# A change to a kernel

A Trainium2 kernel in Tile. Each change is traced through the code before it is run; then its result is given, and at the end why.

## The inputs

From the reference program:

~~~python
D_MODEL = 1024
BATCH = 1
SEQ = 1024
DEPTH = 1
CTX_LEN = 256
GRID_W = 64
EPS = 1e-6
ATT_HEADS = 8
ATT_KV_HEADS = 2
ATT_GROUP = ATT_HEADS // ATT_KV_HEADS
ATT_HEAD_DIM = 64
WINDOW = 128
ATT_BLOCK = 128
ROPE_BASE = 10000.0
ROPE_AXIS_DIM = ATT_HEAD_DIM // 2
ML_HEADS = 4
ML_V_DIM = 128
ML_QK_DIM = 64
ML_CHUNK = 64
ML_CONV = 3
ATT_WIDTH = ATT_HEADS * ATT_HEAD_DIM
ATT_KV_WIDTH = ATT_KV_HEADS * ATT_HEAD_DIM
ML_WIDTH = ML_HEADS * ML_V_DIM
ML_QK_WIDTH = ML_HEADS * ML_QK_DIM
ML_GATES = 4 * ML_HEADS
MIX_WIDTH = ATT_WIDTH + ML_WIDTH
FFN_HIDDEN = -(-8 * D_MODEL // (3 * 256)) * 256
COLS = (ATT_WIDTH, ATT_KV_WIDTH, ATT_KV_WIDTH, ML_QK_WIDTH, ML_QK_WIDTH, ML_WIDTH, ML_WIDTH, ML_GATES)
IN_WIDTH = sum(COLS)
SPLIT_AT = tuple(sum(COLS[:i + 1]) for i in range(len(COLS) - 1))
kernel_name = 'hymba_style_mlstm_swa_sandwich_adaln_block'
_drawn_inputs = setup_inputs
def setup_inputs(seed: int = 0) -> dict:
    key = jax.random.key(seed)
    ks = jax.random.split(key, 20)
    nrm = lambda k, shape, s: jax.random.normal(k, shape, jnp.float32) * s
    fgt = jnp.linspace(3.0, 6.0, ML_HEADS, dtype=jnp.float32)
    zh = jnp.zeros((ML_HEADS,), jnp.float32)
    gate_base = jnp.concatenate([zh, fgt, zh, fgt])
    return {
        'x': nrm(ks[0], (BATCH, SEQ, D_MODEL), 1.0),
        'c': nrm(ks[1], (BATCH, D_MODEL), 1.0),
        'ctx': nrm(ks[2], (BATCH, CTX_LEN, D_MODEL), 1.0),
        'c_ctx': nrm(ks[3], (D_MODEL,), 1.0),
        'w_ada': nrm(ks[4], (DEPTH, D_MODEL, 6 * D_MODEL), 0.5 * D_MODEL ** -0.5),
        'b_ada': nrm(ks[5], (DEPTH, 6 * D_MODEL), 0.02),
        'g_pre_mix': 1.0 + nrm(ks[6], (DEPTH, D_MODEL), 0.05),
        'w_in': nrm(ks[7], (DEPTH, D_MODEL, IN_WIDTH), D_MODEL ** -0.5),
        'w_conv_qk': nrm(ks[8], (DEPTH, ML_CONV, 2 * ML_QK_WIDTH), ML_CONV ** -0.5),
        'b_gates': gate_base[None, :] + nrm(ks[9], (DEPTH, ML_GATES), 0.1),
        'attn_sink': nrm(ks[10], (DEPTH, ATT_HEADS), 0.5),
        'g_mlstm_out': 1.0 + nrm(ks[11], (DEPTH, ML_WIDTH), 0.05),
        'w_out': nrm(ks[12], (DEPTH, MIX_WIDTH, D_MODEL), MIX_WIDTH ** -0.5),
        'g_post_mix': 1.0 + nrm(ks[13], (DEPTH, D_MODEL), 0.05),
        'g_pre_ffn': 1.0 + nrm(ks[14], (DEPTH, D_MODEL), 0.05),
        'w_ffn_in': nrm(ks[15], (DEPTH, D_MODEL, 2 * FFN_HIDDEN), D_MODEL ** -0.5),
        'w_ffn_out': nrm(ks[16], (DEPTH, FFN_HIDDEN, D_MODEL), FFN_HIDDEN ** -0.5),
        'g_post_ffn': 1.0 + nrm(ks[17], (DEPTH, D_MODEL), 0.05),
    }
def setup_inputs(seed=0):
    import zlib
    import numpy as np
    out = dict(_drawn_inputs(seed))
    spreads = {}
    factors = {'g_pre_mix': 2.849,
     'attn_sink': 64.0,
     'g_mlstm_out': 4.108,
     'g_post_mix': 3.656,
     'g_pre_ffn': 2.853,
     'g_post_ffn': 3.802}
    for name, (base, spread) in spreads.items():
        noise = np.random.default_rng([zlib.crc32(name.encode()), seed]).standard_normal(out[name].shape)
        drawn = base * np.exp(spread * noise) if base else spread * noise
        out[name] = __import__('jax').numpy.asarray(drawn.astype(out[name].dtype))
    for name, factor in factors.items():
        out[name] = (out[name] * factor).astype(out[name].dtype)
    return out
~~~

## The kernel

This version passes the check below. Parts that the changes do not touch are left out, as marked.

~~~python
from contextlib import ExitStack
import numpy as np
import concourse.bacc as bacc
import concourse.bass as bass
import concourse.tile as tile
from concourse import mybir
from concourse.bass_utils import run_bass_kernel_spmd
F32 = mybir.dt.float32
F32R = mybir.dt.float32r
AF = mybir.ActivationFunctionType
ALU = mybir.AluOpType
PSUM = bass.MemoryType.PSUM
ADD, SUB, MUL, MAX, MIN = ALU.add, ALU.subtract, ALU.mult, ALU.max, ALU.min
P = 128
D = 1024
KT = D // P
S = 1024
NT = S // P
L = 256
NC_ = L // P
H = 2816
HT = H // P
# ... lines 23 to 26 left out
CID, CUP, CLO, CSEL, CIND = 0, 128, 256, 384, 512
# ... lines 28 to 33 left out
def body(tc, x, ctx, vecs, bcv, bada, gqm, gqf, wada, ws1, ws2, wt, wout, wfi, wfo,
# ... lines 35 to 37 left out
    dma = nc.sync.dma_start
    def open_pool(name, bufs=1, side="left", space=None):
        kw = dict(name=name, bufs=bufs, reuse_waits="tile")
        if space is not None:
            kw["space"] = space
        else:
            kw["side"] = side
        p = tc.tile_pool(**kw)
        return p, p.__enter__()
    def close(p):
        p[0].__exit__(None, None, None)
    def split(hi, lo, raw):
        act.copy(hi, raw)
        dve.tensor_tensor(lo, raw, hi.bitcast(F32), SUB)
# ... lines 52 to 55 left out
    def mm3(ps, a, b, first, last, more=False):
        kw = dict(skip_group_check=more)
        pe.matmul(ps, a[0], b[0], start=first, stop=False, **kw)
        pe.matmul(ps, a[0], b[1], start=False, stop=False, **kw)
        pe.matmul(ps, a[1], b[0], start=False, stop=last, **kw)
    def bcast(ap_row, n=P):
        return ap_row.broadcast_to([n, ap_row.shape[-1]])
    def hcast(t, n=4, w=P):
        return t.rearrange("p (h o) -> p h o", o=1).broadcast_to([t.shape[0], n, w])
# ... lines 65 to 71 left out
    ones = c.tile([P, P], F32, name="ones")
    mF = c.tile([P, P], F32, name="mF")
    mB = c.tile([P, P], F32, name="mB")
    csil = c.tile([P, KT, 2], F32, name="csil")
    st = c.tile([P, 64], F32, name="st")
    scol = c.tile([P, 2, KT], F32, name="scol")
    hcol = c.tile([P, 2, KT], F32, name="hcol")
    sfc = c.tile([P, KT], F32, name="sfc")
    hfc = c.tile([P, KT], F32, name="hfc")
# ... lines 81 to 84 left out
    ident = cst[:, CID:CID + P]
# ... lines 86 to 91 left out
    gtm_d = tc.dram_tile([1, D], F32, name="gtm_d")
    rp = open_pool("R")
    def R(k, name, shape, dt=F32):
        t = rp[1].tile([P, RW], dt, name=name, tag=f"r{k}")
        n = int(np.prod(shape))
        v = t[:, 0:n]
        if len(shape) == 2:
            v = v.rearrange("p (a b) -> p a b", b=shape[1])
        elif len(shape) == 3:
            v = v.rearrange("p (a b c) -> p a b c", b=shape[1], c=shape[2])
        elif len(shape) == 4:
            v = v.rearrange("p (a b c d) -> p a b c d", b=shape[1], c=shape[2], d=shape[3])
        return v
# ... lines 105 to 116 left out
    hl = [htp[1].tile([P, 4, S], F32R, name=f"hl{i}") for i in range(2)]
# ... lines 118 to 124 left out
    a_d = tc.dram_tile([P, P], F32, name="a_d")
# ... lines 126 to 138 left out
    def rms_r(dst, ss):
        act.activation(dst, ss, AF.Sqrt, bias=epst, scale=1.0 / D)
        dve.reciprocal(dst, dst)
    def prep_a(i):
        j = i - NT
        xt = xts[i] = R(4 + i % 4, f"xt{i}", (D,))
# ... lines 145 to 150 left out
        xt = xts.pop(i)
        q, j = (0, i) if i < NT else (1, i - NT)
        hs, ls = (hh, hl) if i < NT else (ch, cl)
        tok = slice(j * P, (j + 1) * P)
        rw = hraw.pop(i)
        for b in range(2):
            pt = pa.tile([P, 4, P], F32, name="pt", tag="tp", bufs=2)
# ... lines 158 to 169 left out
        for kt in range(KT):
# ... lines 171 to 173 left out
                wh, wl = (w2_tile(p, kt // 2 % 2, f"wa{p}{sec}_{kt}")[:, 0:D] for p in "hl")
# ... lines 175 to 194 left out
        for kt in range(KT):
# ... lines 196 to 214 left out
        sl = slice((i - NT) * P, (i - NT + 1) * P)
        return ch[b][:, k, sl], cl[b][:, k, sl]
    def slab(i, n, wh, wl):
        ps = pa.tile([P, 512], F32, name="slab", tag="mm", bufs=4)
        for kt in range(KT):
# ... lines 220 to 225 left out
        ps = slab(i, 272, w1h, w1l)
# ... lines 227 to 253 left out
    def gates():
# ... lines 255 to 264 left out
        act.activation(tm, tm, AF.Ln, bias=one)
# ... lines 266 to 278 left out
        src = v[0]
        dve.tensor_copy(src[64:128, 0:128], u[64:128])
        for k in range(7):
            sh = 1 << k
            dst = cm[64:128] if k == 6 else v[(k + 1) % 2][64:128, 0:128]
            dve.tensor_tensor(dst, src[64:128, 0:128], src[64:128, sh:128 + sh], MAX)
            src = v[(k + 1) % 2]
# ... lines 286 to 302 left out
        act.activation(dc, c1, AF.Exp, bias=mc)
# ... lines 304 to 306 left out
        act.activation(win, aa, AF.Exp, bias=mc)
# ... lines 308 to 310 left out
        pt = pa.tile([P, 3, P], F32, name="pgt", tag="gx", bufs=2)
# ... lines 312 to 320 left out
    def rows_of(n, d):
        s_ = n + 2 if d == 0 else 9 - n
# ... lines 323 to 325 left out
    def ml_weights(n):
        wt_ = R(6 + n % 3, f"w{n}", (2, 4, P))
        for d in range(2):
            s_, r0 = rows_of(n, d)
# ... lines 330 to 337 left out
        ps = slab(i, 384, w2h, w2l)
# ... lines 339 to 368 left out
        ps = [pa.tile([P, 512], F32, name=f"t{j}_{i}", tag="mm", bufs=4) for i in range(3 if with_ctx else 2)]
        for kt in range(KT):
# ... lines 371 to 382 left out
    def conv(ps, w, dsts, scale):
        for seg, d in enumerate(dsts):
            n = L if seg else S
            rw = q2.tile([P, S + 2], F32, name="cr", tag="cr")
# ... lines 387 to 401 left out
    def rope(ps, dst, scale):
        a = q2.tile([P, S + 2], F32, name="ra", tag="cr")
        b = R(15, "rb", (S,))
        for i in range(2):
            sl = slice(i * 512, (i + 1) * 512)
# ... lines 407 to 411 left out
    acc = {}
# ... lines 413 to 422 left out
    def ada_rest2(sec):
        a = acc[sec]
        if sec == 2:
            gr = T(1, "gr")[0:1]
            dma(gr, gqm)
            for i in range(2):
                sl = slice(i * 512, (i + 1) * 512)
# ... lines 430 to 434 left out
        ps = pa.tile([P, KT], F32, name=f"ar{sec}", tag="gx", bufs=2)
        for kt in range(KT):
# ... lines 437 to 455 left out
    def state_step(d, s_):
# ... lines 457 to 461 left out
        kp = kps[d]
# ... lines 463 to 477 left out
    qds, qhl, prs, wo = {}, {}, {}, {}
# ... lines 479 to 490 left out
    def ml_queries(d, j):
        t = qpp[1].tile([P, NT, P], F32, name=f"qb{d}{j}", tag="qb", bufs=2)
        for hb in range(2):
            r = d * 64 + 8 + 2 * j + hb
            src = w_d[r:r + 29:4, :].rearrange("(o m) t -> o m t", o=1).broadcast_to([64, NT, P])
# ... lines 496 to 503 left out
    for j, name in enumerate(TILES):
# ... lines 505 to 508 left out
        ps = tproj(j, name in ("mk0", "mk1", "ak"))
# ... lines 510 to 514 left out
        elif name == "ak":
            kr, ks = R(6, "kr", (S,)), R(7, "ks", (S,))
# ... lines 517 to 519 left out
            th = T(0, "kth")
            for a, b, w, dst in ((kr, ks, S, slice(0, S)), (kc[:, 0:L], kc[:, L:2 * L], L, slice(S, S + L))):
# ... lines 522 to 524 left out
                for g in range(2):
                    act.copy(k2[g][0:64, dst], (b if g else a)[0:64])
                    lo = (a if g else b)[64:P]
# ... lines 528 to 542 left out
        if name == "aq3":
            close(p2)
            aqp = open_pool("attq")
# ... lines 546 to 551 left out
            pool.tensor_scalar(nsk, nsk, -1.0, 1.0, MUL, MUL)
# ... lines 553 to 555 left out
            qpp = open_pool("qb")
# ... lines 557 to 559 left out
        if 0 <= j - 3 < 9:
            s_ = j - 3
            if s_ >= 1 and s_ % 2 == 1:
                k = (s_ - 1) // 2
                cst_[k] = R(k, f"cs{k}", (2, 2, 2, 129))
            for d in range(2):
                state_step(d, s_)
    close(qpp)
    close(htp)
    close(psA)
# ... lines 570 to 576 stand in the diff
        return pb.tile([P, 4, P], F32, name="pt", tag="pt", bufs=3)
    wts, qps, hss = {}, {}, {}
    def ml_load(n):
        wts[n] = R((10, 12, 14)[n % 3], f"wl{n}", (2, 4, P))
        dma(wts[n].rearrange("p d h t -> p (d h t)"), w_dr[n])
        qps[n] = R((13, 15)[n % 2], f"qp{n}", (2, 2, P))
        for d in range(2):
            m = 7 - n if d else n
            dma(qps[n][:, d], q_dr[d, :, :, m * P:(m + 1) * P].rearrange("j p t -> p j t"))
        t = R((9, 11)[n % 2], f"hs{n}", (2, 4, P))
        dma(t[:, 1], so_d[:, :, n * P:(n + 1) * P].rearrange("h p t -> p h t"))
        hss[n] = t[:, 0], t[:, 1]
    def ml_scores(n):
        cols = slice(n * P, (n + 1) * P)
        wt_ = wts[n]
        pS = pb.tile([P, 1024], F32, name="s", tag="s", bufs=2)
        for j in range(2):
            for hb in range(2):
                r = slice(hb * 64, hb * 64 + 64)
                pe.matmul(pS[:, hb * 512 + j * P:hb * 512 + (j + 1) * P], mk[j][r, cols], mq[j][r, cols],
                          start=True, stop=True)
        for d in range(2):
            for hb in range(2):
                w = wt_[:, d, hb::2]
                dve.tensor_tensor(w, w, pS[:, hb * 512:hb * 512 + 2 * P].rearrange("p (j t) -> p j t", j=2), MUL)
    def ml_values(n, d, hb):
        wt_, qp_, hs = wts[n], qps[n], hss[n][0]
        s_, r0 = rows_of(n, d)
# ... lines 605 to 613 left out
        dve.scalar_tensor_tensor(dn, den, -1.0, dn, MUL, MAX)
        dve.reciprocal(dn, dn)
        for j in range(2):
            t = hs[:, 2 * j + hb]
            if d == 0:
                act.activation(t, pv[:, j, 0:128], AF.Copy, scale=dn[:, j:j + 1])
            else:
                dve.scalar_tensor_tensor(t, pv[:, j, 0:128], dn[:, j:j + 1], t, MUL, ADD)
    def ml_norm(n):
        hs = hss[n][0]
        sq = qa.tile([P, 4], F32, name="sq", tag="sq", bufs=2)
        for h in range(4):
            junk = qa.tile([P, P], mybir.dt.bfloat16, name="junk", tag="junk")
            act.activation(junk, hs[:, h], AF.Square, accum_out=sq[:, h:h + 1])
        act.activation(sq, sq, AF.Ln, bias=epst, scale=1.0 / 128)
        act.activation(sq, sq, AF.Exp, scale=-0.5)
        pool.tensor_tensor(hs, hs, hcast(sq), MUL)
    def ml_out(n):
        hs, so = hss.pop(n)
        pt = bank()
        for h in range(4):
            pe.transpose(pt[:, h, :], hs[:, h, :], ident)
# ... lines 636 to 642 stand in the diff
        wo[j] = h, l
    def blocks(n):
        kb0, kb1 = max(n - 1, 0), min(n + 1, NT - 1)
        return kb0, kb1, kb1 - kb0 + 1
    class Soft:
        def __init__(self, i):
            self.i = i
            self.n, self.g = items[i]
            self.pr = prs[i] = qa.tile([P, 4, PW], F32, name="pr_", tag="pr", bufs=3)
            sm = qa.tile([P, 2, 4], F32, name="sm", tag="sm", bufs=3)
            self.mn, self.l = sm[:, 0], sm[:, 1]
            pool.tensor_copy(self.pr[:, :, 0:1], nsk[:, 4 * self.g:4 * self.g + 4].rearrange("p (h o) -> p h o", o=1))
        def scores(self, h):
            n, g = self.n, self.g
            kb0, kb1, nb = blocks(n)
            w = nb * P + L
            m0 = 1 if n == 0 else 5 if n == NT - 1 else 0
            s0 = 512 - nb * P
            qh, ql = qhl[self.i]
            ps = pb.tile([P, 1024], F32, name="s", tag="s", bufs=2)
            for o, kc in ((ps[:, s0:512], slice(kb0 * P, (kb1 + 1) * P)), (ps[:, 512:512 + L], slice(S, S + L))):
                pe.matmul(o, qh[:, h, :], k2[g][:, kc], start=True, stop=False)
                pe.matmul(o, ql[:, h, :], k2[g][:, kc], start=False, stop=True)
            dve.tensor_tensor_reduce(out=self.pr[:, h, 1:w + 1], in0=ps[:, s0:s0 + w],
                                     in1=mask[:, m0:m0 + w // P].rearrange("p a b -> p (a b)"), scale=-1.0,
# ... lines 668 to 679 left out
    class Values:
# ... lines 681 to 687 left out
        def tr(self, t):
            pt = bank()
            for h in range(4):
                pe.transpose(pt[:, h, :], self.pr[:, h, 1 + t * P:1 + (t + 1) * P], ident)
            th = qa.tile([P, 4, P], F32R, name="th_", tag="pth", bufs=3)
# ... lines 693 to 695 left out
        def mm(self, t):
            vt = self.kb0 + t if t < self.nb else NT + t - self.nb
            v2 = av2[:, vt, 2 * self.g:2 * self.g + 2].rearrange("p a v -> p (a v)")
            th, tl = self.p.pop(t)
# ... lines 700 to 718 left out
    for i in range(NIT):
# ... lines 720 to 723 left out
        for k in (PLAN_ML if i < NT else PLAN).split():
# ... lines 725 to 733 left out
            elif op == "O":
                b.out()
            elif op == "A" and a:
                a.scores(n)
            elif op == "N" and a:
                a.norm(n)
            elif op == "V" and i < NT:
                ml_values(i, n // 2, n % 2)
            elif op == "x" and i < NT:
                ml_norm(i)
            elif op == "s" and i + 1 < NT:
                ml_scores(i + 1)
            elif op == "z" and 1 <= i <= NT:
                ml_out(i - 1)
            elif op == "l" and i > NT:
                wout_load(NIT - i)
    close(atp)
    close(aqp)
    close(akp)
    close(gp)
    close(vp)
    close(psB)
    psC = open_pool("psC", space=PSUM)
# ... lines 757 to 909 stand in the diff
        elif k == 2:
            s = tm_[p, "s"]
# ... lines 912 to 1096 stand in the diff
    c = np.zeros((P, NCONST), f)
    c[:, CID:CID + P] = np.eye(P, dtype=f)
    c[:, CUP:CUP + P] = np.triu(np.ones((P, P), f))
    c[:, CLO:CLO + P] = np.tril(np.ones((P, P), f))
    r = np.arange(P)
    head, slot, dr = r % 4, (r // 4) % 16, r // 64
    p = np.arange(P)
    c[:, CSEL:CSEL + P] = (head[:, None] % 2 == p[None, :] // 64)
    col = np.arange(64)
    cd, cs, cj = col // 32, (col // 2) % 16, col % 2
    c[:, CIND:CIND + 64] = ((dr[:, None] == cd) & (slot[:, None] == cs) & (head[:, None] // 2 == cj))
    tok = np.arange(S)
    inv = np.power(f(10000.0), -np.arange(16, dtype=f) / f(16)).astype(f)
    row, colp = (tok // 64).astype(f), (tok % 64).astype(f)
    cos, sin = np.zeros((P, S), f), np.zeros((P, S), f)
# ... lines 1112 to 1117 left out
def pack(i):
# ... lines 1119 to 1124 left out
    tiles = {}
# ... lines 1126 to 1141 left out
    wo = a["w_out"][0]
    wop = np.stack([np.concatenate([wo[64 * j:64 * j + 64], wo[256 + 64 * j:256 + 64 * j + 64]], 0) for j in range(4)]
# ... lines 1144 to 1165 left out
~~~

## The check

Each version is built for the chip and then run in the instruction-level simulator with its race detector on. The run must end, and the outputs must be finite and agree with the reference within bounds. A version can fail by a data race, a semaphore race, a deadlock, NaN or inf, wrong values, a read of memory that it has not written, or a refusal by the build. The simulator fills memory that was never written with NaN and refuses most reads of bytes that still belong to an earlier tile. Tile gives a tile its slot at its first write; tiles of one tag take their slots in the order in which the code first writes them, while other ready work may be reordered; a deadlock over slots is found when the kernel is built. The race detector takes semaphore waits and drains, with what follows from them, as order. Queue order serves between TensorE's matmuls and transposes, except in the row-tile case below; on another engine it does not order a compute instruction's write after an earlier compute instruction's read, whatever the distance. It also counts as data races, when nothing orders them, two engines on one PSUM bank and 32-partition quadrant, reads included; two matmuls from different row tiles of one tiling mode into one bank and quadrant; and two Pool instructions in which different Q7 cores both read or both write the same 16 partitions, the cores being counted from each operand's start partition. A wait on an engine's compute instruction covers its earlier compute instructions. Most reads of SBUF or PSUM bytes last written under another tensor's name are refused, padding included.

## Change 1, to the kernel above

~~~diff
--- before.py
+++ after.py
@@ -570,7 +570,8 @@
     psB = open_pool("psB", space=PSUM)
     pb = psB[1]
     mixp = open_pool("mix", side="right")
-    mix = [mixp[1].tile([P, 8, P], F32, name=f"mix{n}") for n in range(NT)]
+    mixt = mixp[1].tile([P, NT, 8, P], F32, name="mix")
+    mix = [mixt[:, n] for n in range(NT)]
     atp = open_pool("att")
     qa = atp[1]
     def bank():
@@ -636,7 +637,7 @@
         dve.tensor_tensor(mix[n][:, 4:8, :], pt, so, MUL)
     def wout_load(j):
         h, l = R(2 * j, f"woh{j}", (D,), F32R), R(2 * j + 1, f"wol{j}", (D,), F32R)
-        raw = R(2 * j - 1, f"wor{j}", (D,)) if j else qc.tile([P, D], F32, name="wor0", tag="xt2", bufs=3)
+        raw = R(2 * j - 1, f"wor{j}", (D,)) if j else prp[1].tile([P, 2, D], F32, name="wor0", tag="wr", bufs=2)[:, 0]
         dma(raw, wout[j])
         act.copy(h, raw)
         (pool if j else dve).tensor_tensor(l, raw, h.bitcast(F32), SUB)
@@ -757,153 +758,214 @@
     pc = psC[1]
     prp = open_pool("pre")
     h2p = open_pool("h2")
-    bh = {x: [h2p[1].tile([P, 4, 512], F32R, name=f"b{x}{p}") for p in "hl"] for x in ("11", "21", "22")}
+    bh = {x: [h2p[1].tile([P, 4, 512], F32R, name=f"b{x}{p}", tag=f"b{x}{p}") for p in "hl"] for x in ("11", "21", "22")}
     pC = open_pool("pC")
     qc = pC[1]
-    GTm = qc.tile([P, D], F32, name="GTm")
     x1_d = tc.dram_tile([S, D], F32, name="x1_d")
     a_d = tc.dram_tile([HT, P, S], F32, name="a_d2")
+    s_d = tc.dram_tile([HT, P, S], F32, name="s_d")
+    NJ = HT // 2
+    tb_d = tc.dram_tile([NJ, P, 4, 512], F32, name="tb_d")
+    hid = [i // 2 + NJ * (i % 2) for i in range(HT)]
     wout_load(0)
-    dma(GTm, bcast(gtm_d))
-    def sub(out, a, b, eng=None):
-        (eng or dve).tensor_tensor(out, a, b, SUB)
-    def add(out, a, b, eng=None):
-        (eng or dve).tensor_tensor(out, a, b, ADD)
-    wops = {}
+    order = tc.manual_schedule()
+    order.__enter__()
+    def sub(out, a, b):
+        dve.tensor_tensor(out, a, b, SUB)
+    def add(out, a, b):
+        dve.tensor_tensor(out, a, b, ADD)
+    wops, raws, xts2, mhl, ops_, hx = {}, {}, {}, {}, {}, {}
+    def wload(p):
+        raws[p] = prp[1].tile([P, 2, KT, P], F32, name=f"wr{p}", tag="wr", bufs=2)
+        for h in range(2):
+            dma(raws[p][:, h], wfi[hid[p], h])
     def wgate(p, raw):
         w = prp[1].tile([P, 2, KT, P], F32R, name=f"wg{p}", tag="wg", bufs=3)
         split(w[:, 0], w[:, 1], raw)
         wops[p] = {"11": w[:, :, 0:4], "12": w[:, :, 4:8]}
-    def outproj(n):
-        ps = pc.tile([P, D], F32, name="op", tag="op", bufs=2)
-        xt = qc.tile([P, D], F32, name="xt2", tag="xt2", bufs=3)
-        dma(xt, x[n * P:(n + 1) * P])
-        for hf in (1, 0):
-            mh = qc.tile([P, 4, P], F32R, name="mh", tag="mh", bufs=2)
-            ml = qc.tile([P, 4, P], F32R, name="ml", tag="mlo", bufs=2)
-            split(mh, ml, mix[n][:, 4 * hf:4 * hf + 4, :])
-            for k in range(4):
-                j = 4 * hf + k
-                for i in range(2):
-                    sl = slice(i * 512, (i + 1) * 512)
-                    mm3(ps[:, sl], (mh[:, k], ml[:, k]), (wo[j][0][:, sl], wo[j][1][:, sl]), j == 4, j == 3)
-        return ps, xt
-    def outpost(n, ps, xt):
-        ss, r1, s2, r2 = (st[:, 20 + 4 * n + i:21 + 4 * n + i] for i in range(4))
-        t = qc.tile([P, D], F32, name="t2", tag="tmp", bufs=3)
-        act.activation(t, ps, AF.Square, accum_out=ss)
+    def wq4(p):
+        r = raws[p]
+        return r[:, 0, 0:4], r[:, 0, 4:8], r[:, 1, 0:4], r[:, 1, 4:8]
+    def wsum(p, x):
+        a11, a12, a21, a22 = wq4(p)
+        if x == "S3":
+            sub(a11, a11, a21)
+        elif x == "S1":
+            add(a21, a21, a22)
+        elif x == "S2":
+            sub(a22, a22, a11)
+        else:
+            sub(a12, a12, a22)
+    def xload(n):
+        t = xts2[n] = qc.tile([P, D], F32, name="xt2", tag="xt2", bufs=3)
+        dma(t, x[n * P:(n + 1) * P])
+    def mixsplit(n, hf):
+        h = qc.tile([P, 4, P], F32R, name="mh", tag="mh", bufs=2)
+        l = qc.tile([P, 4, P], F32R, name="ml", tag="mlo", bufs=2)
+        split(h, l, mix[n][:, 4 * hf:4 * hf + 4, :])
+        mhl[n, hf] = h, l
+    def omm(n, hf, ks):
+        if hf and 0 in ks:
+            ops_[n] = pc.tile([P, D], F32, name="op", tag="op", bufs=2)
+        h, l = mhl[n, hf]
+        for k in ks:
+            j = 4 * hf + k
+            for i in range(2):
+                sl = slice(i * 512, (i + 1) * 512)
+                mm3(ops_[n][:, sl], (h[:, k], l[:, k]), (wo[j][0][:, sl], wo[j][1][:, sl]), j == 4, j == 3)
+    def ocol(n):
+        return [st[:, 20 + 4 * n + i:21 + 4 * n + i] for i in range(4)]
+    def opost1(n):
+        ss, r1, _, _ = ocol(n)
+        t = hx[n] = qc.tile([P, D], F32, name="t2", tag="tmp", bufs=2)
+        act.activation(t, ops_[n], AF.Square, accum_out=ss)
         rms_r(r1, ss)
-        dve.scalar_tensor_tensor(t, ps, r1, GTm, MUL, MUL)
-        dve.tensor_tensor(xt, xt, t, ADD)
-        dma(x1_d[n * P:(n + 1) * P], xt)
-        act.activation(t, xt, AF.Square, accum_out=s2)
+        dve.scalar_tensor_tensor(t, ops_[n], r1, GTm, MUL, MUL)
+        add(xts2[n], xts2[n], t)
+    def opost2(n):
+        _, _, s2, r2 = ocol(n)
+        act.activation(hx[n], xts2[n], AF.Square, accum_out=s2)
         rms_r(r2, s2)
-        act.activation(t, xt, AF.Copy, scale=r2)
-        return t
-    rb, rt = {}, {}
-    def outtr(n, t):
-        half, i = n // 4, n % 4
-        tok = slice(i * P, (i + 1) * P)
-        r = mixp[1].tile([P, 2, 4, P], F32, name=f"rq{n}", tag=f"mix{n}")
-        (rt if half else rb)[i] = r
-        raws = []
+        act.activation(hx[n], xts2[n], AF.Copy, scale=r2)
+    def xstore(n):
+        dma(x1_d[n * P:(n + 1) * P], xts2[n])
+    def otr(n):
         for b in range(2):
-            pt = pc.tile([P, 4, P], F32, name="ptc", tag="tp", bufs=2)
+            pt = hx[n, b] = pc.tile([P, 4, P], F32, name="ptc", tag="tp", bufs=2)
             for k in range(4):
                 kk = 4 * b + k
-                pe.transpose(pt[:, k, :], t[:, kk * P:(kk + 1) * P], ident)
-            sl = slice(4 * b, 4 * b + 4)
-            rw = qc.tile([P, 4, P], F32, name="h2w", tag="h2w", bufs=2) if half else r[:, b]
-            dve.tensor_tensor(rw, pt, hcast(sfc[:, sl]), MUL)
-            dve.tensor_tensor(rw, rw, hcast(hfc[:, sl]), ADD)
-            if (half, b) != (1, 0):
-                o = bh[f"{b + 1}{half + 1}"]
-                split(o[0][:, :, tok], o[1][:, :, tok], rw)
-            raws.append(rw)
-        if half:
-            e = dve if i == 3 else pool
-            q11, q21 = rb[i][:, 0], rb[i][:, 1]
-            q12, q22 = raws
-            t1, t3 = r[:, 0], r[:, 1]
-            sub(t3, q22, q12, e)
-            sub(t1, q12, q11, e)
-            add(q11, t3, q11, e)
-            sub(q21, q21, q11, e)
+                pe.transpose(pt[:, k, :], hx[n][:, kk * P:(kk + 1) * P], ident)
+    def omod(n):
+        for kk in range(KT):
+            act.activation(mix[n][:, kk], hx[n, kk // 4][:, kk % 4], AF.Identity, scale=sfc[:, kk:kk + 1],
+                           bias=hfc[:, kk:kk + 1])
+    def bsplit(n, b):
+        half, i = n // 4, n % 4
+        o = bh[f"{b + 1}{half + 1}"]
+        tok = slice(i * P, (i + 1) * P)
+        split(o[0][:, :, tok], o[1][:, :, tok], mix[n][:, 4 * b:4 * b + 4])
+    def tsums(i):
+        q11, q21, q12, q22 = (mix[n][:, 4 * b:4 * b + 4] for n in (i, 4 + i) for b in range(2))
+        sub(q22, q22, q12)
+        sub(q12, q12, q11)
+        add(q11, q22, q11)
+        sub(q21, q21, q11)
+    def h2parts(n, step):
+        if n < 4:
+            bsplit(n, step)
+        elif step == 0:
+            bsplit(n, 1)
+        else:
+            tsums(n - 4)
     def mm_fi(ps, w, b, first):
         for k in range(4):
             mm3(ps, (w[:, 0, k], w[:, 1, k]), b[k], first and k == 0, k == 3, more=not first)
     def bop(x):
         return [(bh[x][0][:, k], bh[x][1][:, k]) for k in range(4)]
     xv, zb, tm_ = {}, {}, {}
-    def banks(p):
+    def fi1(p):
         if p == 2:
             xv[p] = [pc.tile([P, 512], F32, name=f"x2_{i}", tag="fp", bufs=2) for i in range(2)]
         else:
             t = pc.tile([P, D], F32, name=f"xv{p}", tag="op", bufs=2)
             xv[p] = [t[:, 0:512], t[:, 512:D]]
-    def fi1(p):
-        banks(p)
         mm_fi(xv[p][0], wops[p]["11"], bop("11"), True)
     def fi2(p):
         mm_fi(xv[p][1], wops[p]["12"], bop("21"), True)
-    ts = {}
+    th = {}
+    TSRC = {"T2": (8, 0, 0), "T1": (12, 4, 0), "T3": (0, 4, 4), "T4": (4, 0, 4)}
+    def tsplit(x, kp, i0, i1):
+        slot, n0, k0 = TSRC[x]
+        if (x, kp) not in th:
+            th[x, kp] = [R(slot + 2 * kp + p, f"t{x}{p}{kp}", (2, 512), F32R) for p in range(2)]
+        src = mixt[:, n0 + i0:n0 + i1, k0 + 2 * kp:k0 + 2 * kp + 2, :].rearrange("p i k t -> p k i t")
+        hi, lo = (o[:, :, i0 * P:i1 * P].rearrange("p k (i t) -> p k i t", t=P) for o in th[x, kp])
+        act.copy(hi, src)
+        dve.tensor_tensor(lo, src, hi.bitcast(F32), SUB)
+    def top(x):
+        return [(th[x, k // 2][0][:, k % 2], th[x, k // 2][1][:, k % 2]) for k in range(4)]
+    xload(0)
+    mixsplit(0, 1)
+    GTm = qc.tile([P, D], F32, name="GTm")
+    dma(GTm, bcast(gtm_d))
+    xload(1)
+    wload(0)
     for n in range(NT):
-        o = outproj(n)
-        if n >= 2:
-            outtr(n - 2, ts.pop(n - 2))
-        ts[n] = outpost(n, *o)
-        if n in (3, 4, 5):
-            raw = qc.tile([P, KT, P], F32, name="prr", tag="xt2", bufs=3)
-            dma(raw, wfi[n - 3, 0])
-            wgate(n - 3, raw)
-    outtr(NT - 2, ts.pop(NT - 2))
-    for p in range(3):
-        fi1(p)
-        fi2(p)
-        if p == 0:
-            outtr(NT - 1, ts.pop(NT - 1))
+        omm(n, 1, range(4))
+        if n:
+            opost1(n - 1)
+        mixsplit(n, 0)
+        if n > 1:
+            h2parts(n - 2, 0)
+        if n:
+            opost2(n - 1)
+            xstore(n - 1)
+        if n == 1:
+            wload(1)
+        if n == 5:
+            g2 = qc.tile([P, KT, P], F32, name="g2", tag="xt2", bufs=3)
+            dma(g2, wfi[hid[2], 0])
+        elif n < 7:
+            xload(n + 2 if n < 5 else n + 1)
+        if n > 1:
+            h2parts(n - 2, 1)
+        omm(n, 0, range(2))
+        if n + 1 < NT:
+            mixsplit(n + 1, 1)
+        if n:
+            otr(n - 1)
+            omod(n - 1)
+        omm(n, 0, range(2, 4))
+        if n in (3, 4):
+            wgate(n - 3, raws[n - 3][:, 0])
+        if n == 6:
+            wgate(2, g2)
+        if n == 5:
+            for x_ in ("S3", "S1"):
+                wsum(0, x_)
+        if n == 7:
+            for x_ in ("T2", "T1"):
+                for kp in range(2):
+                    tsplit(x_, kp, 0, 2)
+    N1 = NT - 1
+    fi1(0)
+    opost1(N1)
+    h2parts(N1 - 1, 0)
+    opost2(N1)
+    h2parts(N1 - 1, 1)
+    fi2(0)
+    xstore(N1)
+    fi1(1)
+    otr(N1)
     close(pC)
-    th = {}
-    def tsplit(x, slot, src):
-        th[x] = [[R(slot + 2 * kp + p, f"t{x}{p}{kp}", (2, 512), F32R) for p in range(2)] for kp in range(2)]
-        for i in range(4):
-            for kp in range(2):
-                split(*(th[x][kp][p][:, :, i * P:(i + 1) * P] for p in range(2)), src(i)[:, 2 * kp:2 * kp + 2])
-    for x, slot, src in (("T2", 8, lambda i: rb[i][:, 0]), ("T1", 12, lambda i: rt[i][:, 0]),
-                         ("T3", 0, lambda i: rt[i][:, 1]), ("T4", 4, lambda i: rb[i][:, 1])):
-        tsplit(x, slot, src)
-    def top(x):
-        return [(th[x][k // 2][0][:, k % 2], th[x][k // 2][1][:, k % 2]) for k in range(4)]
-    close(mixp)
-    gtp = open_pool("gt", side="right")
-    gacc = gtp[1].tile([P, D], F32, name="gacc")
     wq = open_pool("wq")
     qw = wq[1]
-    def wprep(p):
-        raw = qw.tile([P, 2, KT, P], F32, name=f"wr{p}", tag="wr", bufs=2)
-        for h in range(2):
-            dma(raw[:, h], wfi[p, h])
-        if p >= 3:
-            wgate(p, raw[:, 0])
-        a11, a12, a21, a22 = raw[:, 0, 0:4], raw[:, 0, 4:8], raw[:, 1, 0:4], raw[:, 1, 4:8]
-        sm = qw.tile([P, 4, 4, P], F32, name=f"sm{p}", tag="sm")
-        s3, s2, s1, s4 = (sm[:, i] for i in range(4))
-        sub(s3, a11, a21, pool)
-        sub(s2, a22, s3, pool)
-        add(s1, a21, a22, pool)
-        sub(s4, a12, s2, pool)
-        for x, src, nb in (("S2", s2, 2), ("S1", s1, 2), ("S3", s3, 1), ("22", a22, 1), ("S4", s4, 1)):
-            w = qw.tile([P, 2, 4, P], F32R, name=f"w{x}_{p}", tag=f"w{x}", bufs=nb)
-            split(w[:, 0], w[:, 1], src)
-            wops[p][x] = w
+    def wop(p, x):
+        w = qw.tile([P, 2, 4, P], F32R, name=f"w{x}_{p}", tag=f"w{x}", bufs=2 if x == "22" else 1)
+        split(w[:, 0], w[:, 1], wq4(p)[{"S3": 0, "S4": 1, "S1": 2, "S2": 3, "22": 3}[x]])
+        wops[p][x] = w
     def tmp(p, x):
-        t = qw.tile([P, 512], F32, name=f"e{x}{p}", tag=f"e{x}", bufs=2)
-        tm_[p, x] = t
-        return t
-    def fi_step(p, k):
+        tm_[p, x] = qw.tile([P, 512], F32, name=f"e{x}{p}", tag=f"e{x}", bufs=2 if x == "s" else 1)
+        return tm_[p, x]
+    def fm(p, k):
         w = wops[p]
-        if k in (1, 2) and p >= 3:
-            (fi1 if k == 1 else fi2)(p)
+        if k == 1:
+            return fi1(p)
+        if k == 2:
+            return fi2(p)
+        X = xv[p][0]
+        if k == 6:
+            mm_fi(X, w["S2"], top("T2"), False)
+        elif k == 5:
+            zb[p] = pc.tile([P, 4, P], F32, name=f"z{p}", tag="tp", bufs=2).rearrange("p a b -> p (a b)")
+            mm_fi(zb[p], w["S1"], top("T1"), True)
+        elif k == 7:
+            mm_fi(X, w["S3"], top("T3"), False)
+        elif k == 4:
+            mm_fi(X, w["22"], top("T4"), False)
+        else:
+            mm_fi(zb[p], w["S4"], bop("22"), False)
+    def fpost(p, k):
         X, V_ = xv[p]
         if k == 1:
             act.copy(tmp(p, "s"), X)
@@ -912,185 +974,386 @@
             add(s, s, V_)
             act.activation(s, s, AF.Silu)
         elif k == 6:
-            mm_fi(X, w["S2"], top("T2"), False)
             act.copy(tmp(p, "u"), X)
-        elif k == 5:
-            zb[p] = pc.tile([P, 4, P], F32, name=f"z{p}", tag="tp", bufs=2).rearrange("p a b -> p (a b)")
-            mm_fi(zb[p], w["S1"], top("T1"), True)
         elif k == 7:
-            mm_fi(X, w["S3"], top("T3"), False)
             v = tmp(p, "v")
             act.copy(v, X)
             add(v, v, zb[p])
         elif k == 4:
-            mm_fi(X, w["22"], top("T4"), False)
-            tm_[p, "a"] = qw.tile([P, S], F32, name=f"a{p}", tag="a", bufs=2)
+            tm_[p, "a"] = gtp[1].tile([P, S], F32, name=f"a{p}", tag="a", bufs=3)
             dve.tensor_tensor(tm_[p, "a"][:, 0:512], tm_[p, "s"], X, MUL)
         elif k == 3:
-            mm_fi(zb[p], w["S4"], bop("22"), False)
-            u, a = tm_[p, "u"], tm_[p, "a"]
+            u = tm_[p, "u"]
             add(u, u, zb[p])
             act.activation(u, u, AF.Silu)
-            dve.tensor_tensor(a[:, 512:S], u, tm_[p, "v"], MUL)
-            dma(a_d[p], a)
-    def gtf_part(kt):
-        if kt == 0:
-            pool.memset(gacc, 0.0)
-            dma(gacc[0:1], bada[:, 5 * D:6 * D])
-        if kt < KT:
-            t = gtp[1].tile([P, D], F32, name=f"wf{kt}", tag="wf")
-            dma(t, wada[kt * P:(kt + 1) * P, 5 * D:6 * D])
-            dve.scalar_tensor_tensor(gacc, t, csil[:, kt, 0:1], gacc, MUL, ADD)
-        if kt == KT:
-            g = gtp[1].tile([P, D], F32, name="gqf", tag="wf")
-            dma(g, bcast(gqf))
-            for i in range(2):
-                sl = slice(i * 512, (i + 1) * 512)
-                ps = pc.tile([P, 512], F32, name=f"gtf{i}", tag="fp", bufs=2)
-                pe.matmul(ps, ones, gacc[:, sl], start=True, stop=True)
-                dve.tensor_tensor(gacc[:, sl], ps, g[:, sl], MUL)
-    seq = [(p, k) for p in range(3) for k in (1, 2)]
-    seq += [(0, 6), (0, 5), (0, 7), (1, 6), (0, 4), (0, 3), (1, 5), (1, 7), (2, 6), (1, 4), (1, 3), (2, 5), (2, 7),
-            (3, 1), (2, 4), (2, 3)]
-    for p in range(3, HT):
-        seq += [(p, 2), (p, 6), (p, 5), (p, 7)] + ([(p + 1, 1)] if p + 1 < HT else []) + [(p, 4), (p, 3)]
-    wprep(0)
-    for p, k in seq:
-        if k == 6 and p + 1 < HT:
-            wprep(p + 1)
-        fi_step(p, k)
-        if k == 3 and 4 <= p <= 4 + KT:
-            gtf_part(p - 4)
-    GTf = gacc
+    def fpost3(p):
+        dve.tensor_tensor(tm_[p, "a"][:, 512:S], tm_[p, "u"], tm_[p, "v"], MUL)
+    def astore(p):
+        if p % 2:
+            dma(a_d[hid[p]], tm_[p, "a"])
+        else:
+            dma(a_d[hid[p], :, 0:512], tm_[p, "a"][:, 0:512])
+    def aq4(j):
+        a1, a2 = tm_[2 * j, "a"], tm_[2 * j + 1, "a"]
+        return a1[:, 0:512], a1[:, 512:S], a2[:, 0:512], a2[:, 512:S]
+    def ssums_a(j):
+        a11, a21, a12, a22 = aq4(j)
+        sub(a11, a11, a21)
+        add(a21, a21, a22)
+    def ssums_b(j):
+        a11, a21, a12, a22 = aq4(j)
+        sub(a22, a22, a11)
+        sub(a12, a12, a22)
+    def sstore(j):
+        for i in range(2):
+            dma(s_d[hid[2 * j + i]], tm_[2 * j + i, "a"])
+    bt = {}
+    def bload(j):
+        t = bt[j] = gtp[1].tile([P, 4, 512], F32, name=f"bt{j}", tag="bt")
+        dma(t[:, 2], wfo[j, :, 0:512])
+        dma(t[:, 1], wfo[j, :, 512:D])
+        dma(t[:, 3], wfo[j + NJ, :, 0:512])
+        dma(t[:, 0], wfo[j + NJ, :, 512:D])
+    def bsums(j, step):
+        b22, b12, b11, b21 = (bt[j][:, i] for i in range(4))
+        if step == 0:
+            sub(b22, b22, b12)
+            sub(b12, b12, b11)
+        elif step == 1:
+            add(b11, b22, b11)
+        else:
+            sub(b21, b21, b11)
+    gt = {}
+    def gload(k):
+        if k == 0:
+            gt["acc"] = gtp[1].tile([P, D], F32, name="gacc")
+            pool.memset(gt["acc"], 0.0)
+            dma(gt["acc"][0:1], bada[:, 5 * D:6 * D])
+        t = gt[k] = gtp[1].tile([P, D], F32, name=f"wf{k}", tag="wf")
+        dma(t, wada[k * P:(k + 1) * P, 5 * D:6 * D] if k < KT else bcast(gqf))
+    def gacc(k):
+        if k < KT:
+            dve.scalar_tensor_tensor(gt["acc"], gt[k], csil[:, k, 0:1], gt["acc"], MUL, ADD)
+            return
+        for i in range(2):
+            sl = slice(i * 512, (i + 1) * 512)
+            ps = pc.tile([P, 512], F32, name=f"gtf{i}", tag="fp", bufs=2)
+            pe.matmul(ps, ones, gt["acc"][:, sl], start=True, stop=True)
+            gt["p", i] = ps
+    def gmul():
+        for i in range(2):
+            sl = slice(i * 512, (i + 1) * 512)
+            dve.tensor_tensor(gt["acc"][:, sl], gt["p", i], gt[KT][:, sl], MUL)
+    def tsp(x, i0, i1):
+        for kp in range(2):
+            tsplit(x, kp, i0, i1)
+    def wsums(p, xs="S3 S1 S2 S4"):
+        for x in xs.split():
+            wsum(p, x)
+    fpost(0, 1)
+    wop(0, "22")
+    wsums(0, "S2 S4")
+    tsp("T2", 2, 3)
+    omod(N1)
+    fi2(1)
+    wop(0, "S2")
+    h2parts(N1, 0)
+    h2parts(N1, 1)
+    fi1(2)
+    tsp("T2", 3, 4)
+    tsp("T1", 2, 4)
+    wop(0, "S1")
+    fpost(1, 1)
+    fm(0, 6)
+    tsp("T3", 0, 4)
+    wop(0, "S3")
+    fm(0, 5)
+    fpost(0, 6)
+    fpost(0, 2)
+    fm(0, 7)
+    tsp("T4", 0, 4)
+    close(mixp)
+    gtp = open_pool("gt", side="right")
+    wop(1, "22")
+    fm(2, 2)
+    fpost(0, 7)
+    wop(0, "S4")
+    wload(2)
+    wsums(1)
+    fm(0, 4)
+    wop(1, "S2")
+    wop(1, "S1")
+    fm(0, 3)
+    fpost(0, 4)
+    wop(1, "S3")
+    fm(1, 6)
+    fpost(0, 3)
+    wop(1, "S4")
+    fpost3(0)
+    wload(3)
+    fpost(2, 1)
+    fm(1, 5)
+    fpost(1, 6)
+    fpost(1, 2)
+    astore(0)
+    fm(1, 7)
+    wop(2, "22")
+    wgate(3, raws[3][:, 0])
+    fm(3, 1)
+    fpost(1, 7)
+    wsums(2)
+    fm(1, 4)
+    wop(2, "S2")
+    fm(1, 3)
+    fpost(1, 4)
+    wop(2, "S1")
+    fm(2, 6)
+    fpost(1, 3)
+    wop(2, "S3")
+    fpost3(1)
+    wop(2, "S4")
+    wload(4)
+    fpost(3, 1)
+    fm(2, 5)
+    fpost(2, 6)
+    fpost(2, 2)
+    astore(1)
+    fm(2, 7)
+    wop(3, "22")
+    fm(3, 2)
+    fpost(2, 7)
+    wsums(3)
+    fm(2, 4)
+    ssums_a(0)
+    ssums_b(0)
+    wop(3, "S2")
+    fm(2, 3)
+    fpost(2, 4)
+    wop(3, "S1")
+    fm(3, 6)
+    fpost(2, 3)
+    wop(3, "S3")
+    fpost3(2)
+    wop(3, "S4")
+    sstore(0)
+    wload(5)
+    fm(3, 5)
+    fpost(3, 6)
+    fpost(3, 2)
+    astore(2)
+    wgate(4, raws[4][:, 0])
+    fm(3, 7)
+    wop(4, "22")
+    fm(4, 1)
+    fpost(3, 7)
+    wsums(4)
+    fm(3, 4)
+    wop(4, "S2")
+    fpost(4, 1)
+    fm(3, 3)
+    fpost(3, 4)
+    wop(4, "S1")
+    wop(4, "S3")
+    wgate(5, raws[5][:, 0])
+    wop(5, "22")
+    NQ = 7 * NJ
+    fraw, fopd = {}, {}
+    def fsrc(q):
+        s_, j = q // NJ + 1, q % NJ
+        lo, hi = slice(0, 512), slice(512, D)
+        a = {1: a_d[j][:, lo], 2: a_d[j + NJ][:, lo], 3: s_d[j][:, hi], 4: s_d[j + NJ][:, hi], 5: s_d[j][:, lo],
+             6: s_d[j + NJ][:, lo], 7: a_d[j + NJ][:, hi]}[s_]
+        b = {1: wfo[j][:, lo], 2: wfo[j + NJ][:, lo], 3: tb_d[j][:, 1], 4: tb_d[j][:, 2], 5: tb_d[j][:, 0],
+             6: wfo[j + NJ][:, hi], 7: tb_d[j][:, 3]}[s_]
+        return a, b
+    def fload(r):
+        if 2 * r >= NQ:
+            return
+        pool_, tag, n = ((prp, "wr", 2), (prp, "wr", 2), (gtp, "bt", 1), (h2p, "b22h", 1))[r % 4]
+        t = pool_[1].tile([P, 2, 2, 512], F32, name=f"fr{r}", tag=tag, bufs=n)
+        for i in range(2):
+            if 2 * r + i < NQ:
+                fraw[2 * r + i] = t[:, i].rearrange("p a b -> p (a b)")
+                for k, s_ in enumerate(fsrc(2 * r + i)):
+                    dma(t[:, i, k], s_)
+    def fop(q):
+        if q >= NQ:
+            return
+        pool_, tag, n = ([(prp, "wg", 3)] * 3 + [(h2p, x, 1) for x in ("b11h", "b11l", "b21h", "b21l")])[q % 7]
+        o = pool_[1].tile([P, 2, D], F32R, name=f"fo{q}", tag=tag, bufs=n)
+        split(o[:, 0], o[:, 1], fraw.pop(q))
+        fopd[q] = o
+        if q % 2:
+            fload(q // 2 + 4)
+    def fmm(bk, q, m, last):
+        s_, j = q // NJ + 1, q % NJ
+        fresh = s_ in (1, 2, 3)
+        o = fopd[q]
+        t = slice(m * P, (m + 1) * P)
+        mm3(bk[m], (o[:, 0, t], o[:, 1, t]), (o[:, 0, 512:D], o[:, 1, 512:D]), fresh and j == 0, last, more=not fresh)
+    X4, Y4 = [], []
+    def fstep(q):
+        for m in range(4):
+            fmm(X4 if q // NJ + 1 not in (2, 3, 6) else Y4, q, m, False)
+    LAST = HT - 1
+    for p in range(4, HT):
+        j, k = p - 5, p - 5
+        end = p == LAST
+        fm(p, 2)
+        fpost(p - 1, 3)
+        wop(p, "S4")
+        fpost3(p - 1)
+        if p + 2 < HT:
+            wload(p + 2)
+        else:
+            fload(p + 2 - HT)
+        if p < LAST:
+            wsum(p + 1, "S3")
+        if 0 <= j - 1 < NJ:
+            dma(tb_d[j - 1], bt[j - 1])
+        if p % 2 and p > 4:
+            sstore(p // 2 - 1)
+        if k - 1 == KT:
+            gmul()
+        fm(p, 6)
+        fpost(p, 2)
+        if p < LAST:
+            wsums(p + 1, "S1 S2 S4")
+        astore(p - 1)
+        fm(p, 5)
+        fpost(p, 6)
+        if p < LAST:
+            wop(p + 1, "S2")
+        if p % 2 == 0:
+            ssums_a(p // 2 - 1)
+        if 0 <= k <= KT:
+            gload(k)
+        if p == HT - 2:
+            fload(2)
+        if end:
+            fop(1)
+        fm(p, 7)
+        if p < LAST:
+            wop(p + 1, "S1")
+        if 0 <= j < NJ:
+            bsums(j, 0)
+        if not end:
+            fm(p + 1, 1)
+        else:
+            X4 += [pc.tile([P, 512], F32, name=f"fx{i}", tag="fp", bufs=2) for i in range(2)]
+            t = pc.tile([P, D], F32, name="fx2", tag="op", bufs=2)
+            X4 += [t[:, 0:512], t[:, 512:D]]
+            fstep(0)
+        fpost(p, 7)
+        if p < LAST:
+            wop(p + 1, "S3")
+        if 0 <= j < NJ:
+            bsums(j, 1)
+        if end:
+            fop(2)
+        fm(p, 4)
+        if not end:
+            fpost(p + 1, 1)
+        if 0 <= j < NJ:
+            bsums(j, 2)
+        if 0 <= k <= KT:
+            gacc(k)
+        if p % 2 == 0:
+            ssums_b(p // 2 - 1)
+        if end:
+            fop(3)
+        fm(p, 3)
+        fpost(p, 4)
+        if p + 2 < HT:
+            wgate(p + 2, raws[p + 2][:, 0])
+            wop(p + 2, "22")
+        elif not end:
+            fop(0)
+        if 0 <= j + 1 < NJ:
+            bload(j + 1)
+    GTf = gt["acc"]
+    sv, uv, vv, cv = ([t[:, i] for k in s_ for t in [R(k, f"{n}{k}", (2, 512))] for i in range(2)]
+                      for n, s_ in (("s", (8, 9)), ("u", (10, 11)), ("v", (12, 13)), ("c", (14, 15))))
+    xres, later = {}, []
+    def fcol(n):
+        return [st[:, 20 + 4 * n + i:21 + 4 * n + i] for i in range(3)]
+    def half_done(n, c_, src, dst):
+        act.activation(qw.tile([P, 512], F32, name="jk", tag="es", bufs=2), src, AF.Square, accum_out=fcol(n)[c_])
+        dve.tensor_tensor(dst, src, GTf[:, c_ * 512:(c_ + 1) * 512], MUL)
+    def x1load(n):
+        xres[n] = R(n, f"xr{n}", (2, 512))
+        dma(xres[n].rearrange("p a b -> p (a b)"), x1_d[n * P:(n + 1) * P])
+    def row_done(n, parts):
+        s0, s1_, r = fcol(n)
+        dve.tensor_tensor(r, s0, s1_, ADD)
+        rms_r(r, r)
+        for c_, t in enumerate(parts):
+            dve.scalar_tensor_tensor(t, t, r, xres[n][:, c_], MUL, ADD)
+            dma(out[n * P:(n + 1) * P, c_ * 512:(c_ + 1) * 512], t)
+    def spost(s_, m):
+        s, u, v = sv[m], uv[m], vv[m]
+        if s_ == 1:
+            act.copy(s, X4[m])
+        elif s_ == 2:
+            add(s, s, Y4[m])
+            later.append(lambda: half_done(m, 0, s, s))
+        elif s_ == 4:
+            act.copy(u, X4[m])
+        elif s_ == 5:
+            act.copy(v, X4[m])
+            add(v, v, Y4[m])
+            later.append(lambda: half_done(4 + m, 1, v, v))
+        elif s_ == 6:
+            add(u, u, Y4[m])
+            later.append(lambda: (half_done(m, 1, u, u), row_done(m, (s, u))))
+        elif s_ == 7:
+            half_done(4 + m, 0, X4[m], cv[m])
+            row_done(4 + m, (cv[m], v))
+    LA = 4
+    for s_ in range(1, 8):
+        q0 = (s_ - 1) * NJ
+        KL = 4 if s_ == 7 else 2
+        if s_ == 2:
+            t = pc.tile([P, D], F32, name="fy0", tag="op", bufs=2)
+            Y4 += [t[:, 0:512], t[:, 512:D]]
+            Y4 += [pc.tile([P, 4, P], F32, name=f"fy{i}", tag="tp", bufs=2).rearrange("p a b -> p (a b)")
+                   for i in range(2)]
+        for j in range(NJ - KL):
+            q = q0 + j
+            fop(q + LA) if q else None
+            if q:
+                fstep(q)
+            if q == 0:
+                fpost(LAST, 3)
+                fop(4)
+                fpost3(LAST)
+                fload(3)
+            if q == 1:
+                astore(LAST)
+            if q == 4:
+                ssums_a(NJ - 1)
+            if q == 5:
+                ssums_b(NJ - 1)
+            if q == 7:
+                sstore(NJ - 1)
+            if s_ == 5 and j < 8:
+                x1load(j)
+            if later:
+                later.pop(0)()
+        for j in range(NJ - KL, NJ):
+            fop(q0 + j + LA)
+        bk = Y4 if s_ in (2, 3, 6) else X4
+        for m in range(4):
+            for j in range(NJ - KL, NJ):
+                fmm(bk, q0 + j, m, j == NJ - 1)
+            spost(s_, m)
+    order.__exit__(None, None, None)
+    close(gtp)
     close(wq)
     close(h2p)
     close(prp)
     close(rp)
     close(psC)
-    psD = open_pool("psD", space=PSUM)
-    ff = [psD[1].tile([P, 512], F32, name=f"ff{i}", tag=f"ff{i}") for i in range(8)]
-    pF = open_pool("pF")
-    qf = pF[1]
-    NJ = HT // 2
-    fo = {x: [qf.tile([P, 512], F32, name=f"f{x}_{j}", tag=f"{x}_{j}") for j in range(NJ)]
-          for x in ("b12", "a21", "b21", "a12")}
-    sv, uv, vv = (qf.tile([P, 4, 512], F32, name=n, tag=n) for n in ("sv", "uv", "vv"))
-    def ftmp(x, j, bufs=3):
-        return qf.tile([P, 512], F32, name=f"{x}{j}", tag=x, bufs=bufs)
-    fo |= {x: [qf.tile([P, 512], F32, name=f"f{x}_{j}", tag=f"{x}_{j}") for j in range(NJ)] for x in ("b11", "a11")}
-    def la(t, r, k, j):
-        dma(t, a_d[j + NJ * (k - 1), :, (r - 1) * 512:r * 512])
-        return t
-    def lb(t, k, c_, j):
-        dma(t, wfo[j + NJ * (k - 1), :, (c_ - 1) * 512:c_ * 512])
-        return t
-    fbanks = [[ff[i] for i in (6, 7, 2, 3)], [ff[i] for i in (4, 0, 1, 5)]]
-    X4, Y4 = fbanks
-    def fsrc(stage, j):
-        f = {x: fo[x][j] for x in fo}
-        if stage == 1:
-            return la(f["a11"], 1, 1, j), lb(f["b11"], 1, 1, j)
-        if stage == 2:
-            return la(f["a12"], 1, 2, j), lb(f["b21"], 2, 1, j)
-        if stage == 3:
-            la(f["a21"], 2, 1, j)
-            a22 = la(ftmp("ax", j), 2, 2, j)
-            lb(f["b12"], 1, 2, j)
-            s1, t1 = ftmp("sx", j, 2), ftmp("tx", j, 2)
-            add(s1, f["a21"], a22)
-            sub(t1, f["b12"], f["b11"])
-            sub(f["a11"], f["a11"], f["a21"], pool)
-            sub(f["a21"], a22, f["a11"], pool)
-            return s1, t1
-        if stage == 4:
-            b22 = lb(ftmp("bx", j), 2, 2, j)
-            sub(f["b12"], b22, f["b12"], pool)
-            add(f["b11"], f["b12"], f["b11"])
-            sub(f["b21"], f["b21"], f["b11"], pool)
-            return f["a21"], f["b11"]
-        if stage == 5:
-            return f["a11"], f["b12"]
-        if stage == 6:
-            sub(f["a12"], f["a12"], f["a21"], pool)
-            return f["a12"], lb(ftmp("bx", f"r{j}"), 2, 2, j)
-        return la(ftmp("ax", f"r{j}"), 2, 2, j), f["b21"]
-    spare = [f"a11_{j}" for j in range(NJ)] + [f"b12_{j}" for j in range(8, NJ)] + [f"b11_{j}" for j in range(8, NJ)]
-    def fops(stage, j):
-        a, b = fsrc(stage, j)
-        if stage == 7 and j >= NJ - 4:
-            q = 4 * (j - NJ + 4)
-            o = [qf.tile([P, 512], F32R, name=f"o{j}_{i}", tag=spare[q + i]) for i in range(4)]
-        else:
-            t = qf.tile([P, 4, 512], F32R, name=f"o{stage}_{j}", tag="o", bufs=3)
-            o = [t[:, i] for i in range(4)]
-        split(o[0], o[1], a)
-        split(o[2], o[3], b)
-        return o
-    def mm_fo(ps, o, m, first, last, fresh):
-        t = slice(m * P, (m + 1) * P)
-        mm3(ps, (o[0][:, t], o[1][:, t]), (o[2], o[3]), first, last, more=not fresh)
-    def fcol(n):
-        return (st[:, 20 + 4 * n + i:21 + 4 * n + i] for i in range(3))
-    def half_done(n, c_, src, dst):
-        j = qf.tile([P, 512], mybir.dt.bfloat16, name="jk", tag="jk", bufs=2)
-        act.activation(j, src, AF.Square, accum_out=list(fcol(n))[c_])
-        dve.tensor_tensor(dst, src, GTf[:, c_ * 512:(c_ + 1) * 512], MUL)
-    xres = {}
-    def xload(n):
-        b = "b11" if n < 4 else "b12"
-        for c_ in range(2):
-            t = xres[n, c_] = qf.tile([P, 512], F32, name=f"xr{n}_{c_}", tag=f"{b}_{2 * (n % 4) + c_}")
-            dma(t, x1_d[n * P:(n + 1) * P, c_ * 512:(c_ + 1) * 512])
-    def row_done(n, parts):
-        s0, s1_, r = fcol(n)
-        dve.tensor_tensor(r, s0, s1_, ADD)
-        rms_r(r, r)
-        for c_, t in enumerate(parts):
-            dve.scalar_tensor_tensor(t, t, r, xres[n, c_], MUL, ADD)
-            dma(out[n * P:(n + 1) * P, c_ * 512:(c_ + 1) * 512], t)
-    cl_ = {}
-    for stage in range(1, 8):
-        bk = Y4 if stage in (2, 3, 6) else X4
-        first = stage in (1, 2, 3)
-        KL = 4 if stage == 7 else 2
-        if stage == 6:
-            for n in range(4):
-                xload(n)
-        if stage == 7:
-            for n in range(4, 8):
-                xload(n)
-            cl_["c21"] = qf.tile([P, 4, 512], F32, name="c21", tag="sv")
-        for j in range(NJ - KL):
-            o = fops(stage, j)
-            for m in range(4):
-                mm_fo(bk[m], o, m, first and j == 0, False, first)
-        os_ = [fops(stage, j) for j in range(NJ - KL, NJ)]
-        for m in range(4):
-            for k in range(KL):
-                mm_fo(bk[m], os_[k], m, False, k == KL - 1, first)
-            s, u, v = sv[:, m], uv[:, m], vv[:, m]
-            if stage == 1:
-                act.copy(s, X4[m])
-            elif stage == 2:
-                add(s, s, Y4[m])
-                half_done(m, 0, s, s)
-            elif stage == 4:
-                act.copy(u, X4[m])
-            elif stage == 5:
-                act.copy(v, X4[m])
-                add(v, v, Y4[m])
-                half_done(4 + m, 1, v, v)
-            elif stage == 6:
-                add(u, u, Y4[m])
-                half_done(m, 1, u, u)
-                row_done(m, (s, u))
-            elif stage == 7:
-                y = cl_["c21"][:, m]
-                half_done(4 + m, 0, X4[m], y)
-                row_done(4 + m, (y, v))
-    close(pF)
-    close(gtp)
-    close(psD)
     close(cp)
 def _consts():
     f = np.float32
~~~

### Trace

1. Hunks in order.
 - `mix`: eight tiles become one `mixt` [P, NT, 8, P] with views.
 - `wout_load`: raw for j = 0 moves to `prp` tag `wr` (bufs 2).
 - Third hunk: `bh` gets explicit tags; `s_d`, `tb_d`, `hid` are new. `tc.manual_schedule()` is entered, and the output projection, norm, transpose and Strassen-type sums are rewritten as hand-ordered steps on tags `wr`, `wg`, `xt2`, `tmp`, `mh`, `mlo`, PSUM `op`, `tp`, `fp`.
 - Fourth hunk: FFN-in posts, `a` (bufs 3) and `bt`, `wf`, `gacc` in `gtp`, in-place sums, DRAM stores, then FFN-out streamed through `wr`, `bt`, `b22h`, `wg`, `b11h`..`b21l`. `psD` and `pF` go.

2. Is `wor0` legal? `prp` is opened before `wout_load(0)`; [P, 2, D] F32 is 8 KiB, as is `wr{p}` [P, 2, KT, P]; `[:, 0]` is [P, D]. It holds one `wr` slot; `wload(0)` takes the other, and `wload(1)` at n = 1 takes the first after the split of `wor0`. This closes.

3. Projection loop by hand. `xt2` has three slots in order x0..x6, `g2`, x7. At n = 1 `xload(3)` follows `xstore(0)`; at n = 5 `g2` replaces x4, whose `xstore(4)` is just above; at n = 6 `xload(7)` replaces x5, stored that trip. `tmp` has two slots, and `otr(n-1)` ends each one's use in its trip. PSUM `op` is 2×2 banks, `tp` 2, `fp` 2: eight. `ops_[n]` replaces `ops_[n-2]`, last read by `opost1(n-2)` in trip n-1. Fits in written order.

4. Does `omod` overwrite `mix[n]` too early? It runs a trip after `mixsplit(n, 0)`, and both halves were split by then. The modulation takes `sfc`, `hfc` per partition on ScalarE and reads its input `hx[n, b]` from PSUM, which is legal. `bsplit` of "11", "21" (n < 4) precedes `tsums(n-4)`; "22" is split at step 0, before `tsums` at step 1. At n = 7 `tsplit(x_, kp, 0, 2)` needs `tsums(0)` and `tsums(1)`, made by `h2parts(4)` and `h2parts(5)`, both done.

5. `TSRC` values: T3 = q22-q12 is in `mix[4+i][:, 4:8]` (n0 = 4, k0 = 4); T1 = q12-q11 in (4, 0); T2 in (0, 0); T4 in (0, 4). All four match. Slots 8–15 held `wo[4..7]`, last read by `omm(7, 1, ...)`; 0–7 held `wo[0..3]`, last read at the end of n = 7. The operands have three free dims, equal shapes on both sides.

6. Are the in-place weight sums ordered? `wgate` reads `raw[:, 0]` before `S3` overwrites it, and `wop(p, "22")` precedes `S2`. For p = 0: `wgate(0)` at n = 3, S3/S1 at n = 5, `wop(0, "22")`, then S2, S4. S2 = a22-(a11-a21), S4 = a12-S2: the same as the old values.

7. Can a read of X come after further accumulation? `fpost(p, 1)` must precede `fm(p, 6)`: for p = 2 it stands before `fm(1, 5)`, while `fm(2, 6)` is later; for p = 3 before `fm(2, 5)`. `fpost(p, 6)` precedes `fm(p, 7)`; `fpost(p, 7)` precedes `fm(p, 4)` and `fm(p, 3)`. Values hold.

8. Single-slot weight tags: `wop(p+1, "S2")` follows `fm(p, 6)`, S1 follows `fm(p, 5)`, S3 follows `fm(p, 7)`, and S4 at the next top follows `fm(p, 3)`. `wload(p+2)` follows `wop(p, "S4")`. `eu` and `ev` are freed by `fpost3(p-1)` before `fpost(p, 6)`. `a3` needs `a0` free: `sstore(0)` is before `fpost(3, 4)`. `a5` needs `a2`: `sstore(1)` is at p = 5, before `fpost(5, 4)`. Each of these fits in written order.

9. Next `bt`. `gtp[1].tile([P, 4, 512], F32, name=f"bt{j}", tag="bt")` gives no bufs, and `open_pool("gt", side="right")` defaults to `bufs=1`, so one slot. With `j = p - 5`:
 - p = 4 (j = -1): the last lines run `bload(0)`; bt0 takes the slot.
 - p = 5 (j = 0): `0 <= j - 1` is false, so nothing is stored. `bsums(0, 0..2)` work in place. The end runs `bload(j + 1)` = `bload(1)`, whose first DMA writes bt1.
 - p = 6 (j = 1): near the top, `dma(tb_d[j - 1], bt[j - 1])` stores bt0. This is bt0's last read.
 So bt1's first write stands before the store that frees bt0.

10. Can the store go first? All of these DMAs use `dma = nc.sync.dma_start`, one queue. With free scheduling the store is ready after `bsums(0, 2)` and could be taken ahead of the blocked load. But this code lies between `order.__enter__()` and `order.__exit__(...)` of `tc.manual_schedule()`, after every earlier slot handover was laid out to hold in written order. In that order the sync queue meets `bload(1)`, which must wait for bt0's release; that release needs a store queued behind it. No second buffer and no earlier reader ends bt0. This is a cycle over a slot, and the build looks for it. The implementation of `manual_schedule` is not printed; its name and its use are what fix the order.

11. Remaining places. `wf`: `gload(k)` and `gacc(k)` share a trip; `gmul` reads `gt[KT]` with no later `gload`. That single-slot tag is fine, unlike `bt`. `fload(2)` reuses `bt` at p = 20, after bt10's store at p = 16. `fop(q)` cycles seven slots: `fop(q+4)` replaces q-3, whose `fstep` is past; in the tail, q0+14 replaces q0+7, done.

12. FFN-out values: `tb_d` index 0 = b22-b12 (stage 5 with S3), 1 = b12-b11 (stage 3 with S1), 2 = T2 (stage 4 with S2), 3 = b21-T2 (stage 7 with a22). `astore` comes before `ssums_a` for both pair members, so `a_d` holds original blocks. Each stage-6 closure runs in stage 7's first seven trips, before `row_done(4 + m)`. No wrong value is seen.

13. Weighing: arithmetic, PSUM banks and the other tags agree. The one disagreement is bt1's slot against bt0's later store, on the same queue, under a fixed order. If the order is kept as written, this is certain on every run and is met at build time, ahead of any numeric result. The forecast is a deadlock over the `bt` slot; the doubt is whether the manual order lets the store overtake the load.

Verdict before the run: it deadlocks (chance of passing: 21 in 100).

### Result

The version deadlocked.

~~~text
DeadlockException: Deadlock detected!
Tile bt1_6619 (needed by I-6620, InstDMACopy from kernel.py::1013) is waiting for a slot of tag 'bt' of pool 'gt' (bufs=1); all of that tag's slots are held by bt0_6476.
If the tiles on a line above must be live at the same time, raise bufs= for their tag or give some of them another tag.
  line 1425, in kernel: with tile.TileContext(nc, schedule_with_timeline_sim=True) as tc:
~~~

## Trying a fix

Steps 9 and 10 found this fault. In the message `bt1` waits at a DMA on tag `bt`, `bufs=1`, held by `bt0`; `bload(1)` at the end of p = 5 stands before `dma(tb_d[0], bt[0])` in p = 6. The store has to come first, without a second 8 KiB slot.

~~~diff
--- before.py
+++ after.py
@@ -1210,6 +1210,4 @@
         if p < LAST:
             wsum(p + 1, "S3")
-        if 0 <= j - 1 < NJ:
-            dma(tb_d[j - 1], bt[j - 1])
         if p % 2 and p > 4:
             sstore(p // 2 - 1)
@@ -1270,4 +1268,6 @@
         elif not end:
             fop(0)
+        if 0 <= j < NJ:
+            dma(tb_d[j], bt[j])
         if 0 <= j + 1 < NJ:
             bload(j + 1)
~~~

Each `bt` tile is now loaded, summed by `bsums`, stored, and only then replaced, so one slot suffices for bt0 to bt10 and is free long before `fload(2)` at p = 20. All eleven stores remain and no space is added. A recount of `wr`, `wg`, `a`, the `w` tags and the PSUM tags finds no similar inversion. The doubt is a fault hidden behind this build stop, such as a race. Chance of passing: 76 in 100.

The patched version passed the check.

The run confirms that one `bt` slot suffices once `dma(tb_d[j], bt[j])` stands ahead of `bload(j + 1)`; the patched version was not run on a chip. The patch cures the fault and keeps all eleven stores. It gives up the store's later place: the next trip's `wload` now queues behind it. Moving the load below the old store, near the top of the next trip, is another place to mend, untested here.

## Why change 1 failed

The deciding rule has two parts. By the check's text a tile takes its slot at its first write. The slot is free only after the old tile's last access, and the message agrees: `bt1` waits while `bt0` holds the only slot. The implementation of `tc.manual_schedule()` is not printed. That it keeps the written order is borne out by the two runs: they differ only in where the store of `bt` is written, and the deadlock goes with it. Before the change there was no `bt` tag: the FFN-out operands `b11`, `b12` and `b21` had a tag for each `j`, and no `tc.manual_schedule()` stood around the code.

On a chip. The build stops while the instructions are being ordered, so no program exists and nothing reaches a chip.

The trace in hindsight. Steps 9 and 10 decided it and hold: they name the slot, the two tiles and the order that the result reports.

Step 10 rested on a guess about `manual_schedule`, which the result supports. The patched version settles step 11's other tags at the build.

To carry over. When a change streams tiles through a one-slot tag in a manually ordered loop, check for each trip that the old tile's last use, a store to DRAM included, is written before the next tile's first write.
